# A change to a kernel

A Trainium2 kernel in Tile. Each change is traced through the code before it is run; then its result is given, and at the end why.

## The inputs

From the reference program:

~~~python
D_MODEL = 1024
BATCH = 1
SEQ = 1024
DEPTH = 1
MEM_LEN = 256
EPS = 1e-6
GLA_HEADS = 4
GLA_DK = 64
GLA_DV = 128
GLA_RANK = 16
GLA_TAU = 16.0
GLA_CHUNK = 64
SWA_HEADS = 8
SWA_KV_HEADS = 2
SWA_DH = 64
WINDOW = 128
REL_BUCKETS = 32
REL_MAX_DIST = 128
CROSS_HEADS = 4
CROSS_DH = D_MODEL // CROSS_HEADS
D_FF = 2816
CONV_WIDTH = 3
GLA_KW = GLA_HEADS * GLA_DK
GLA_VW = GLA_HEADS * GLA_DV
SWA_QW = SWA_HEADS * SWA_DH
SWA_KVW = SWA_KV_HEADS * SWA_DH
D_MIX = GLA_VW + SWA_QW
IN_SPLITS = (GLA_KW, GLA_KW, GLA_VW, GLA_VW, GLA_RANK, SWA_QW, SWA_KVW, SWA_KVW)
D_IN = 2320
kernel_name = "hybrid_gla_swa_parallel_heads"
_drawn_inputs = setup_inputs
def setup_inputs(seed: int = 0) -> dict:
    key = jax.random.key(seed)
    ks = jax.random.split(key, 24)
    f32 = jnp.float32
    def nrm(k, shape, scale):
        return jax.random.normal(k, shape, f32) * scale
    def gain(k, shape):
        return 1.0 + 0.02 * jax.random.normal(k, shape, f32)
    return {
        "x": nrm(ks[0], (BATCH, SEQ, D_MODEL), 1.0),
        "mem": nrm(ks[1], (BATCH, MEM_LEN, D_MODEL), 1.0),
        "norm_mix": gain(ks[2], (DEPTH, D_MODEL)),
        "w_in": nrm(ks[3], (DEPTH, D_MODEL, D_IN), D_MODEL ** -0.5),
        "w_alpha": nrm(ks[4], (DEPTH, GLA_RANK, GLA_KW), GLA_RANK ** -0.5),
        "b_alpha": nrm(ks[5], (DEPTH, GLA_KW), 0.1),
        "gla_gain": gain(ks[6], (DEPTH, GLA_DV)),
        "rel_bias": nrm(ks[7], (REL_BUCKETS, SWA_HEADS), 0.5),
        "sinks": nrm(ks[8], (DEPTH, SWA_HEADS), 0.5),
        "w_out": nrm(ks[9], (DEPTH, D_MIX, D_MODEL), D_MIX ** -0.5),
        "norm_cross": gain(ks[10], (DEPTH, D_MODEL)),
        "norm_mem": gain(ks[11], (DEPTH, D_MODEL)),
        "w_q_c": nrm(ks[12], (DEPTH, D_MODEL, D_MODEL), D_MODEL ** -0.5),
        "w_k_c": nrm(ks[13], (DEPTH, D_MODEL, D_MODEL), D_MODEL ** -0.5),
        "w_v_c": nrm(ks[14], (DEPTH, D_MODEL, D_MODEL), D_MODEL ** -0.5),
        "w_o_c": nrm(ks[15], (DEPTH, D_MODEL, D_MODEL), D_MODEL ** -0.5),
        "norm_ffn": gain(ks[16], (DEPTH, D_MODEL)),
        "w_up": nrm(ks[17], (DEPTH, D_MODEL, 2 * D_FF), D_MODEL ** -0.5),
        "conv_w": nrm(ks[18], (DEPTH, CONV_WIDTH, 2 * D_FF), CONV_WIDTH ** -0.5),
        "conv_b": nrm(ks[19], (DEPTH, 2 * D_FF), 0.01),
        "w_down": nrm(ks[20], (DEPTH, D_FF, D_MODEL), D_FF ** -0.5),
        "norm_final": gain(ks[21], (D_MODEL,)),
    }
def setup_inputs(seed=0):
    import zlib
    import numpy as np
    out = dict(_drawn_inputs(seed))
    spreads = {}
    factors = {'norm_mix': 3.032,
     'b_alpha': 2.792,
     'gla_gain': 6.208,
     'sinks': 28.939,
     'norm_cross': 8.0,
     'norm_mem': 8.0,
     'norm_ffn': 12.017,
     'conv_b': 24.029,
     'norm_final': 7.523}
    for name, (base, spread) in spreads.items():
        noise = np.random.default_rng([zlib.crc32(name.encode()), seed]).standard_normal(out[name].shape)
        drawn = base * np.exp(spread * noise) if base else spread * noise
        out[name] = __import__('jax').numpy.asarray(drawn.astype(out[name].dtype))
    for name, factor in factors.items():
        out[name] = (out[name] * factor).astype(out[name].dtype)
    return out
~~~

## The kernel

This version passes the check below. Parts that the changes do not touch are left out, as marked.

~~~python
# ... lines 1 to 3 stand in the diff
import concourse.bass as bass
import concourse.tile as tile
from concourse import mybir
from concourse.masks import make_identity
F32 = mybir.dt.float32
F32R = mybir.dt.float32r
BF16 = mybir.dt.bfloat16
I32 = mybir.dt.int32
AF = mybir.ActivationFunctionType
ALU = mybir.AluOpType
PSUM = bass.MemoryType.PSUM
DRAM = bass.MemoryType.DRAM
P = 128
T = 1024
D = 1024
NT = T // P
NK = D // P
MEM = 256
DFF = 2816
NJ = DFF // P
EPS = 1e-6
BUCKETS = 32
NREL = 383
NW = 6
NPLAIN = 3
# ... lines 29 to 31 left out
def rel_onehot():
    m = np.zeros((BUCKETS + 1, NREL), np.float32)
    for i in range(NREL):
# ... lines 35 to 37 left out
        elif n < 16:
# ... lines 39 to 43 left out
class Layer:
    def __init__(self, ctx, tc, a, out):
        self.tc, self.nc, self.a, self.out = tc, tc.nc, a, out
        e = ctx.enter_context
        self.const = e(tc.tile_pool(name="const", bufs=1))
        self.tiny = e(tc.tile_pool(name="tiny", bufs=3))
        self.dram = e(tc.tile_pool(name="dram", bufs=1, space=DRAM))
# ... lines 51 to 55 left out
    def pool(self, name, side="left"):
        with self.tc.tile_pool(name=name, bufs=1, side=side, reuse_waits="tile") as p:
            yield lambda tag, shape=(P, T), dt=F32, bufs=1: p.tile(list(shape), dt, name=self.name(tag), tag=tag,
                                                                  bufs=bufs)
    def wslot(self, s, shape=(P, NK, P)):
        return self.wnew("w", shape, F32R, NW)
    def stage(self, shape=(P, NK, P)):
        return self.wnew("st", shape, F32, 3)
    def small(self, s, shape, dt=F32, bufs=3):
        return self.tiny.tile(list(shape), dt, name=self.name(s), tag=s, bufs=bufs)
    def bc_tile(self, s):
        return self.const.tile([P, T], F32, name=self.name(s), tag="bc", bufs=1)
    @contextmanager
    def banks(self, **roles):
# ... lines 70 to 72 left out
    def bank(self, role):
        return self.psum.tile([P, 512], F32, name=self.name("ps" + role), tag=role, bufs=self.roles[role])
    def split(self, src, hi, lo, gain=None):
        nc = self.nc
        if gain is None:
            h = nc.scalar.copy(out=hi, in_=src)
            l = nc.vector.tensor_tensor(out=lo, in0=src, in1=hi.bitcast(F32), op=ALU.subtract)
        else:
            h = nc.scalar.mul(out=hi, in_=src, mul=gain)
            l = nc.vector.scalar_tensor_tensor(out=lo, in0=src, scalar=gain, in1=hi.bitcast(F32),
                                               op0=ALU.mult, op1=ALU.subtract)
        return h, l
    def load(self, pieces, shape=(P, NK, P), alloc=None, parts=1, gains=None):
        st = self.fetch(pieces, shape)
# ... lines 87 to 90 left out
        hi, lo = alloc("wh", shape), alloc("wl", shape)
# ... lines 92 to 95 left out
    def fetch(self, pieces, shape=(P, NK, P)):
        st = self.stage(shape)
        for dst, src in pieces:
# ... lines 99 to 103 left out
    def load_cols(self, w, c0, gains=None):
        return self.load(self.columns(w, c0), gains=gains)
    def mm3(self, out, lh, ll, rh, rl, start, stop):
        mm = self.nc.tensor.matmul
        mm(out, lhsT=lh, rhs=rh, start=start, stop=False)
        mm(out, lhsT=lh, rhs=rl, start=False, stop=False)
        mm(out, lhsT=ll, rhs=rh, start=False, stop=stop)
    def proj_t(self, w, act, evac, order=range(NK), role="F"):
        hi, lo = w
        order = list(order)
        for h in range(2):
            ps = self.bank(role)
            for k in order:
                xh, xl = act(k, h)
                self.mm3(ps, hi[:, k], lo[:, k], xh, xl, k == order[0], k == order[-1])
            evac(slice(512 * h, 512 * h + 512), ps)
    @staticmethod
    def whole(tiles):
        return lambda k, h: tuple(t[:, 512 * h:512 * h + 512] for t in tiles[k])
    def rsqrt(self, dst, ssq, n, width):
        nc = self.nc
        for f in self.rsqrt_steps(dst, ssq, n, width):
            f()
    def rsqrt_steps(self, dst, ssq, n, width):
        nc = self.nc
        v = self.small("rs_v", [P, 8])[:, :width]
        t = self.small("rs_t", [P, 8])[:, :width]
        y = self.small("rs_y", [P, 8])[:, :width]
        def guess():
            nc.vector.tensor_scalar(out=v, in0=ssq, scalar1=1.0 / n, scalar2=EPS, op0=ALU.mult, op1=ALU.add)
            nc.scalar.activation(out=t, in_=v, func=AF.Ln)
            nc.scalar.activation(out=y, in_=t, func=AF.Exp, scale=-0.5)
        def newton():
            nc.vector.tensor_tensor(out=t, in0=y, in1=y, op=ALU.mult)
            nc.vector.tensor_tensor(out=t, in0=t, in1=v, op=ALU.mult)
            nc.vector.tensor_scalar(out=t, in0=t, scalar1=-0.5, scalar2=1.5, op0=ALU.mult, op1=ALU.add)
            nc.vector.tensor_tensor(out=dst, in0=y, in1=t, op=ALU.mult)
        return guess, newton
    def sumsq(self, src, acc, n):
        junk = self.const.tile([P, T], BF16, name=self.name("junk"), tag="junk", bufs=1)
        self.nc.scalar.activation(out=junk[:, :n], in_=src, func=AF.Square, accum_out=acc)
    def broadcast_rows(self, cols, bc, halves=(0, 1), role="O"):
        nc = self.nc
        for h in halves:
            ps = self.bank(role)
            for i in range(4):
# ... lines 150 to 155 stand in the diff
        for i in range(NT):
            nc.tensor.matmul(ps[:, i:i + 1], lhsT=sq[:, i * P:(i + 1) * P], rhs=self.ones[:, 0:1],
                             start=True, stop=True)
        r = self.small("rstd", [P, NT])
        self.rsqrt(r, ps[:, :NT], D, NT)
        return r
    def act_set(self, s, after):
        with self.tc.issue_after(after.ins):
            self.nc.scalar.preload_act_table_set(s)
    def constants(self):
        nc, a, const = self.nc, self.a, self.const
        nc.scalar.preload_act_table_set(EXP_LN)
        self.ident = const.tile([P, P], F32, name="ident")
        make_identity(nc, self.ident)
        self.ones = const.tile([P, P], F32, name="ones")
        nc.vector.memset(self.ones, 1.0)
        rows = [("norm_mix", a["norm_mix"], 8), ("norm_mem", a["norm_mem"], 8), ("norm_cross", a["norm_cross"], 8),
                ("norm_ffn", a["norm_ffn"], 8), ("gla_gain", a["gla_gain"], 1), ("conv_b", a["conv_b"], 44),
                ("cw0", a["conv_w"][:, 0], 44), ("cw1", a["conv_w"][:, 1], 44), ("cw2", a["conv_w"][:, 2], 44)]
        self.vec = const.tile([P, 2 * P], F32, name="vec")
        self.col = {}
        self.vec_rows = rows
        self.vec_at = 0
    def vectors(self, group, new, queue):
        nc, base = self.nc, self.vec_at
        v = new("vrows", [P, P], bufs=2)
        at = 0
        for nm, src, n in group:
            queue.dma_start(out=v[at:at + n, :], in_=src.rearrange("o (n p) -> (o n) p", p=P))
            self.col[nm] = base + at
            at += n
        ps = self.bank("O")
        nc.tensor.transpose(ps[:, :at], v[:at, :], self.ident[:at, :at])
        nc.vector.tensor_copy(out=self.vec[:, base:base + at], in_=ps[:, :at])
        self.vec_at += at
# ... lines 191 to 202 left out
    def v(self, nm, i=0):
        c = self.col[nm] + i
        return self.vec[:, c:c + 1]
    def swa_bias(self, new):
# ... lines 207 to 212 left out
        ps = self.bank("O")
# ... lines 214 to 216 left out
        line = self.dram.tile([8, NREL], F32, name="line")
# ... lines 218 to 223 left out
        src = skew[:, 127:127 + P * (NREL - 1)].rearrange("h (q i) -> q h i", i=NREL - 1)
# ... lines 225 to 229 left out
        ps = self.bank("O")
# ... lines 231 to 238 left out
    def memory_rows(self):
        nc, a = self.nc, self.a
        rows = []
# ... lines 242 to 253 left out
    def memory_transposed(self, rows, new):
        nc = self.nc
        parts = [[new("wg", [P, 3, MEM], F32R, 8) for _ in range(2)] for _ in range(3)]
# ... lines 257 to 267 left out
    def memory_parts(self, new):
# ... lines 269 to 273 left out
        weights, banks, keys = {}, [], []
        def room():
            return new("la", [P, 2, 512], F32R, 2)
# ... lines 277 to 285 left out
        def prepare(n):
            if n < 8:
                c, k = 2 * (n // 4), 2 * (n % 4)
                shape, pieces = (P, 2, 512), [(lambda t: t, wv[:, k:k + 2, 256 * c:256 * c + 512])]
            else:
                shape, pieces = (P, NK, P), self.columns(a["w_k_c"][0], (n - 8) * P)
# ... lines 292 to 332 left out
        for k, (hi, lo) in enumerate(self.x):
# ... lines 334 to 353 left out
    def row_tile(self, i, weights, evac, role="F"):
        n, hs, ls = weights
        ps = self.bank(role)
# ... lines 357 to 365 left out
        def evac(i, ps):
            r = self.rstd[:, i:i + 1]
            nc.scalar.mul(out=self.ga[:, i], in_=ps[:, 0:16], mul=r)
            for d, c in ((self.sv, 16), (self.gva, 144)):
                nc.vector.tensor_scalar(out=d[:, i], in0=ps[:, c:c + P], scalar1=r, scalar2=None, op0=ALU.mult)
# ... lines 371 to 386 left out
        st = [load_weights(0, 3), load_weights(3, 6)]
# ... lines 388 to 391 left out
        self.rstd = self.const.tile([P, NT], F32, name="rstd_x")
# ... lines 393 to 411 left out
        with self.tc.manual_schedule(engines={e.PE, e.DVE, e.Activation}):
# ... lines 413 to 440 left out
        def evac(i, ps):
            self.nc.vector.tensor_scalar(out=self.gvb[i // 2][:, i % 2], in0=ps[:, :n],
                                         scalar1=self.rstd[:, i:i + 1], scalar2=None, op0=ALU.mult)
        ps = [self.bank(r) for r in "FFS"]
# ... lines 445 to 462 left out
        for _ in self.cols_parts(t, w, scale):
# ... lines 464 to 466 left out
        hi, lo = w
# ... lines 468 to 479 left out
        for tiles, tag, c0, n, scale in ((self.gk, "gk", 256, 2, 1.0), (self.gq, "gq", 0, 2, 0.125),
                                         (self.gr, "gr", 1024, 4, 1.0)):
# ... lines 482 to 488 left out
        self.sq = []
# ... lines 490 to 502 left out
        nc.scalar.copy(out=wal, in_=wf)
# ... lines 504 to 510 left out
        at = new("prob", [96, T], F32R, 4)
        halves = [slice(0, 512), slice(512, 1024)]
# ... lines 513 to 556 left out
        nc.scalar.copy(out=self.ke[:, g].rearrange("p i c -> p (i c)"), in_=pk)
# ... lines 558 to 566 left out
        parts = self.cols_gla(keep)
# ... lines 568 to 592 left out
        def parts(*which):
            for n in which:
                out[n] = multiply(n)
# ... lines 596 to 604 left out
        with self.tc.manual_schedule(engines={mybir.EngineType.DVE, mybir.EngineType.Activation}):
# ... lines 606 to 678 left out
        ps = [self.bank("S").rearrange("p (q t v) -> p q t v", q=2, t=2) for _ in range(2)]
# ... lines 680 to 687 left out
    def gla_states(self, i, state, ps, new, between=None):
# ... lines 689 to 717 left out
        mm = self.nc.tensor.matmul
# ... lines 719 to 733 left out
    def gla_norm(self, po, new, after=None):
# ... lines 735 to 768 left out
        sl = slice((i % 4) * P, (i % 4 + 2) * P)
# ... lines 770 to 772 left out
    def swa(self, new, fill):
        nc = self.nc
        self.ow_d = self.dram.tile([2, 2, 2, P, T], F32, name="ow_d")
        with self.tc.manual_schedule(engines={mybir.EngineType.PE}):
            probs, last = self.swa_softmax(0, new)
            for b in range(NT):
                done = probs
                if b < NT - 1:
                    probs, last = self.swa_softmax(b + 1, new)
# ... lines 782 to 790 left out
    def swa_softmax(self, b, new):
# ... lines 792 to 795 left out
        ps = [[self.bank("S").rearrange("p (t k) -> p t k", t=2) for _ in range(2)] for _ in range(2)]
# ... lines 797 to 803 left out
        for u in range(2):
# ... lines 805 to 813 left out
            us = slice(4 * u, 4 * u + 4)
# ... lines 815 to 817 left out
            for n in range(4):
                last = nc.scalar.activation(out=prob[:, n, :nk], in_=prob[:, n, :nk], func=AF.Exp,
# ... lines 820 to 822 left out
            last = nc.scalar.activation(out=es, in_=es, func=AF.Exp)
# ... lines 824 to 843 left out
    def swa_values(self, b, pts, new):
# ... lines 845 to 854 left out
        for s, t in enumerate(ow):
            for u in range(2):
                dst = self.ow_d[s, u, b // 4].rearrange("p (t q) -> p t q", t=2)[:, :, (b % 4) * P:(b % 4 + 1) * P]
                src = t[:, 256 * u:256 * u + 256].bitcast(F32).rearrange("p (t q) -> p t q", t=2)
                nc.gpsimd.dma_start(out=dst, in_=src)
    def swa_mix(self):
        for h in range(2):
            for u in range(2):
                hi, lo = (self.xnew("x", [P, 2, 512], F32R, 16) for _ in range(2))
# ... lines 864 to 868 left out
    def mix_out(self, new, hcnew):
        nc, a = self.nc, self.a
        w = a["w_out"][0]
        self.h1_d = self.dram.tile([NK, P, T], F32, name="h1_d")
        self.hc = []
        ss = self.bc_tile("ss")
        for j in range(NK):
            c = slice(j * P, (j + 1) * P)
            pieces = [(lambda t: t[:, 0:4], w[0:512, c].rearrange("(kt p) c -> p kt c", p=P))]
            for g in range(2):
                pieces.append((lambda t, g=g: t[64 * g:64 * g + 64, 4:8],
                               w[512 + 256 * g:768 + 256 * g, c].rearrange("(kt p) c -> p kt c", p=64)))
            if j % 2 == 0:
                self.hc.append(self.act_pair(hcnew))
            def evac(sl, ps, j=j):
                res = new("res", [P, 512], bufs=3)
                nc.gpsimd.dma_start(out=res, in_=self.xt_d[j, :, sl])
                hi, lo = self.hc[j // 2][sl.start // 512]
                self.add_residual(ps, res, ss[:, sl], j == 0, hi[:, j % 2], lo[:, j % 2], self.v("norm_cross", j), new)
                nc.gpsimd.dma_start(out=self.h1_d[j, :, sl], in_=res)
            with self.tc.issue_after(self.turned.ins), self.tc.issue_after(self.scaled.ins):
                self.proj_t(self.load(pieces), lambda k, h: self.mix[k, h], evac, order=(4, 5, 6, 7, 0, 1, 2, 3))
        self.ss_cross = ss
    @staticmethod
    def act_pair(new):
        return [Layer.act_part(new, h) for h in range(2)]
    @staticmethod
    def act_part(new, h):
        return tuple(new(f"act{h}", [P, 2, 512], F32R, 8) for _ in range(2))
    @staticmethod
    def paired(acts):
        return lambda k, h: tuple(t[:, k % 2] for t in acts[k // 2][h])
    def add_residual(self, ps, res, ss, first, hi, lo, gain, new):
        nc = self.nc
        nc.vector.tensor_tensor(out=res, in0=ps, in1=res, op=ALU.add)
        if hi is not None:
            self.split(res, hi, lo, gain)
        if first:
            nc.scalar.activation(out=ss, in_=res, func=AF.Square)
        else:
# ... lines 909 to 915 stand in the diff
        self.oc = []
        act = self.paired(self.hc)
        for h in range(4):
            q = [(new("q", dt=F32R, bufs=8), new("q", dt=F32R, bufs=8)) for _ in range(2)]
            kt = new("kv", [P, 2, 2, MEM], F32R, 4)
            vm = new("kv", [P, 2, 2, MEM], F32R, 4)
            nc.sync.dma_start(out=kt.bitcast(F32).rearrange("p s d m -> p (s d m)"), in_=self.k_d[h])
            nc.sync.dma_start(out=vm.bitcast(F32).rearrange("p s d m -> p (s d m)"), in_=self.v_d[h])
            for d in range(2):
                def evac(sl, ps, d=d):
                    self.split(ps, q[d][0][:, sl], q[d][1][:, sl])
                self.proj_t(self.load_cols(a["w_q_c"][0], (2 * h + d) * P), act, evac)
                if h == d == 0:
                    rc = self.rstd_of_sum(self.ss_cross)
# ... lines 930 to 936 stand in the diff
                    for i in range(2):
                        tk = slice((2 * g + i) * P, (2 * g + i + 1) * P)
                        for d in range(2):
                            self.mm3(ps[:, i], q[d][0][:, tk], q[d][1][:, tk], kt[:, 0, d], kt[:, 1, d],
                                     d == 0, d == 1)
                    mx = self.small("cmx", [P, 2])
                    nc.vector.tensor_reduce(out=mx, in_=ps, axis=mybir.AxisListType.X, op=ALU.max)
                    nc.vector.tensor_tensor(out=mx, in0=mx, in1=nrs[:, 2 * g:2 * g + 2], op=ALU.mult)
                    pr = cpnew("cp", [P, 2, MEM], bufs=3)
                    den = self.small("cden", [P, 2])
                    for i in range(2):
                        nc.scalar.activation(out=pr[:, i], in_=ps[:, i], func=AF.Exp, bias=mx[:, i:i + 1],
                                             scale=rs[:, 2 * g + i:2 * g + i + 1], accum_out=den[:, i:i + 1])
                    nc.vector.reciprocal(out=den, in_=den)
                    for i in range(2):
                        nc.vector.tensor_scalar(out=pr[:, i], in0=pr[:, i], scalar1=den[:, i:i + 1], scalar2=None,
                                                op0=ALU.mult)
                    pt = self.bank("T").rearrange("p (k q) -> p k q", k=2)
                    for k in range(2):
                        for i in range(2):
# ... lines 957 to 1015 stand in the diff
        self.s = [[] for _ in range(4)]
        for q in range(4):
            x0, x1 = self.h2[q], self.h2[4 + q]
            tt(out=x1[:, t1], in0=x0[:, t1], in1=x1[:, t1], op=ALU.add)
            tt(out=x0[:, t1], in0=x0[:, t0], in1=x0[:, t1], op=ALU.subtract)
            tt(out=x0[:, t0], in0=x1[:, t1], in1=x0[:, t0], op=ALU.subtract)
            tt(out=x1[:, t0], in0=x1[:, t0], in1=x0[:, t0], op=ALU.subtract)
            for n, t in enumerate((x1[:, t1], x0[:, t0], x0[:, t1], x1[:, t0])):
                self.s[n].append(t)
    def ffn_split_sums(self, hcnew, which):
        for n, half in which:
            parts = [self.act_part(hcnew, half) for _ in range(2)]
            dst = [(t[0][:, q], t[1][:, q]) for t in parts for q in range(2)]
            for src, (hi, lo) in zip(self.s[n - 1], dst):
                self.split(src, hi, lo)
            self.s[n - 1] = dst
# ... lines 1032 to 1061 stand in the diff
        tt(out=g[:, hi4], in0=g[:, hi4], in1=v[:, hi4], op=ALU.subtract)
        t3, t2 = parts(v, lambda: wnew("wx", [P, NK, P], F32R, 2))
        t1, t4 = parts(g, lambda: self.wslot("w"))
        return b11, b21, b22, t1, t2, t3, t4
    def up_winograd(self, j, weights, new, xnew):
        nc = self.nc
        tt = nc.vector.tensor_tensor
        b11, b21, b22, t1, t2, t3, t4 = weights
        s1, s2, s3, s4 = self.s
        def product(ps, b, a, first):
            for q in range(4):
                for n, (l, r) in enumerate(((0, 0), (0, 1), (1, 0))):
                    nc.tensor.matmul(ps, lhsT=b[l][:, q], rhs=a[q][r], start=first and q == 0 and n == 0,
                                     stop=first and q == 3 and n == 2, skip_group_check=not first)
        ug, uv = new("uy", bufs=4), new("uy", bufs=4)
        v1, u2, u3 = (xnew("c", [P, 512], bufs=4) for _ in range(3))
        p1, p6, p5 = (self.bank("FS"[j % 2]) for _ in range(3))
        t0, t1s = slice(0, 512), slice(512, 1024)
        product(p1, b11, self.ab[0, 0], True)
        nc.scalar.copy(out=v1, in_=p1)
        product(p6, t2, s2, True)
        tt(out=u2, in0=p6, in1=v1, op=ALU.add)
        product(p1, b21, self.ab[0, 1], False)
        nc.scalar.copy(out=ug[:, t0], in_=p1)
        product(p6, t3, s3, False)
        tt(out=u3, in0=p6, in1=v1, op=ALU.add)
        product(p5, t1, s1, True)
        tt(out=uv[:, t1s], in0=p5, in1=u3, op=ALU.add)
        product(p1, t4, self.ab[1, 1], True)
        tt(out=ug[:, t1s], in0=p1, in1=u3, op=ALU.add)
        product(p5, b22, s4, False)
        tt(out=uv[:, t0], in0=p5, in1=u2, op=ALU.add)
        return ug, uv
    def conv(self, u, j, new):
# ... lines 1096 to 1098 left out
        for s, nm in ((1, "cw1"), (2, "cw0")):
            nc.vector.scalar_tensor_tensor(out=y[:, s:], in0=u[:, :T - s], scalar=self.v(nm, j), in1=y[:, s:],
                                           op0=ALU.mult, op1=ALU.add)
        return y
    def ffn_up(self, j, us, new):
        nc = self.nc
        yg = self.conv(us[0], j, new)
        yv = self.conv(us[1], NJ + j, new)
        last = nc.scalar.activation(out=yg, in_=yg, func=AF.Silu)
        nc.vector.tensor_tensor(out=yg, in0=yg, in1=yv, op=ALU.mult)
        nc.gpsimd.dma_start(out=self.g_d[j], in_=yg)
        return last
    def down_loads(self, pre, hcnew):
        nc, n = self.nc, NJ // 2
        slots = iter([lambda: pre("pre", [P, 2, 512], F32, 6)] * 6 + [lambda: hcnew("act0", [P, 2, 512], F32, 8)] * 8 +
                     [lambda: hcnew("act1", [P, 2, 512], F32, 8)] * 8 +
                     [lambda: self.dnew("res", [P, 2, 512], F32, 17)] * 17)
        a = {(h, kh): [None] * n for h in range(2) for kh in range(2)}
        b = {(kh, c): [None] * n for kh in range(2) for c in range(2)}
        def fetch(x, key, k, tile, count):
            x[key][k:k + count] = [tile[:, q] for q in range(count)]
            if x is a:
                src = self.g_d[n * key[1] + k:n * key[1] + k + count, :, 512 * key[0]:512 * key[0] + 512]
                src = src.rearrange("k p t -> p k t")
            else:
                src = self.a["w_down"][0, (n * key[0] + k) * P:(n * key[0] + k + count) * P,
# ... lines 1125 to 1139 left out
    def ffn_down(self, pre, hcnew):
        nc, n = self.nc, NJ // 2
        tt = nc.vector.tensor_tensor
        sub, add, mult = ALU.subtract, ALU.add, ALU.mult
        a, b, blocks, ends, stream = self.down_loads(pre, hcnew)
        a11, a12, a21, a22 = a[0, 0], a[0, 1], a[1, 0], a[1, 1]
        b11, b12, b21, b22 = b[0, 0], b[0, 1], b[1, 0], b[1, 1]
# ... lines 1147 to 1152 left out
        def operand(src, new=None):
# ... lines 1154 to 1159 left out
        def product(ps, left, right, first, before=(), later=(), ops=(), tail=1, end=None):
            lows = {}
            def step(i, k, g, w):
                tk = slice(i * P, (i + 1) * P)
                for m, (l, r) in enumerate(((0, 0), (0, 1), (1, 0))):
                    nc.tensor.matmul(ps[i], lhsT=g[:, l, tk], rhs=w[:, r], start=first and k == 0 and m == 0,
                                     stop=first and k == n - 1 and m == 2, skip_group_check=not first)
            ops, later = list(ops), list(later)
            srcs = [None] * len(ops)
            def more(k):
                while len(srcs) <= min(k + 1, n - 1):
                    srcs.append((left(len(srcs)), right(len(srcs))))
                if len(ops) <= k < n:
                    new = pre if tail > 3 and k == n - 1 else None
                    ops.append(tuple(operand(t, new) for t in srcs[k]))
                    lows[k] = self.low
            more(0)
            for f in before:
                f()
            more(AHEAD - 1)
            for k in range(n):
                if k < n - tail:
                    for i in range(4):
                        step(i, k, *ops[k])
                elif k == n - tail:
                    for q in range(k, n):
                        more(q)
                    if end:
                        for f in later:
                            f()
                        end(lambda i: [step(i, q, *ops[q]) for q in range(n - tail, n)])
                        break
                    for i in range(4):
                        for q in range(k, n):
                            step(i, q, *ops[q])
                more(k + AHEAD)
                cut = len(later) // (n - k) if k < n - 1 else len(later)
                for f in later[:cut]:
                    f()
                later = later[cut:]
            return lows
# ... lines 1201 to 1229 left out
        def finish(t, r, done, dc, todo, tc, queue=nc.gpsimd):
# ... lines 1231 to 1233 left out
            def two():
                sl = slice(512 * tc, 512 * tc + 512)
# ... lines 1236 to 1273 left out
        def s1(k):
# ... lines 1275 to 1279 left out
        late = [half_row(c12[i], c11[i], i, 0) for i in range(4)]
        y = [self.bank(r) for r in "FSFS"]
        product(y, s1, lambda k: b11[k], True, done)
        def t2(k):
# ... lines 1284 to 1290 left out
        before = [snapshot(x[i], c22[i], 4 + i, 1) for i in range(4)]
# ... lines 1292 to 1298 left out
        def s4(k):
# ... lines 1300 to 1306 left out
        def end(bank):
            with self.tc.manual_schedule(engines={mybir.EngineType.PE, mybir.EngineType.DVE,
# ... lines 1309 to 1311 left out
                rows = [finish(i, factors[i][0], c11[i], 0, c12[i], 1, nc.scalar if i == 3 else nc.gpsimd)
                        for i in range(4)]
                for i in range(4):
# ... lines 1315 to 1320 left out
                    rows[i][0]()
                rows[3][1]()
        product(y, s4, lambda k: b22[k], False, [half_row(x[i], c21[i], 4 + i, 0) for i in range(4)], later, tail=4,
                end=end)
    def run(self):
        self.mix = {}
        wstack, psums = ExitStack(), ExitStack()
        self.wnew = wstack.enter_context(self.pool("wpool", "right"))
        xs = ExitStack()
        with xs:
            self.xnew = xs.enter_context(self.pool("xpool", "right"))
            with self.pool("keep") as keep:
                psums.enter_context(self.banks(F=2, S=4, O=2))
# ... lines 1334 to 1341 left out
                    self.gla_gates(keep, new)
                    self.cols_swa(new)
                    self.save_x(new)
                    self.gate_silu(self.swa(new, self.swa_fill(keep)))
                    first = self.row_weights([(640, 384)], range(4))
                with self.pool("p2") as new, self.tc.manual_schedule(engines={mybir.EngineType.PE}):
                    n, hs, ls = self.row_weights([(640, 384)], range(4, NK), lambda s, sh: new("wg", sh, F32R, 8))
                    rows = self.memory_rows()
                    self.rows_b(new, (n, first[1] + hs, first[2] + ls), self.memory_transposed(rows, new))
                    prepare, multiply = self.memory_parts(new)
                    xs.close()
                    self.xnew = xs.enter_context(self.pool("mix", "right"))
                    self.gla(new, prepare, multiply)
            hcs, o8s = ExitStack(), ExitStack()
            hcs.enter_context(self.pool("shift"))("shift", [P, 304])
            hcnew = hcs.enter_context(self.pool("hc"))
            o8 = o8s.enter_context(self.pool("o8"))
            with self.pool("p3") as new:
                self.mix_out(new, hcnew)
# ... lines 1361 to 1379 stand in the diff
                            self.ffn_sums()
                        silu = self.ffn_up(j - 1, us, new)
                        us = self.up_plain(weights, new)
                    self.ffn_split_sums(hcnew, ((2, 0), (1, 0)))
                    weights = self.up_weights(NPLAIN, wnew)
                    self.ffn_split_sums(hcnew, ((3, 1), (4, 1)))
                    silu = self.ffn_up(NPLAIN - 1, us, new)
                pre = pres.enter_context(self.pool("pre"))
                with self.pool("xy") as xnew:
                    for j in range(NPLAIN, NJ):
                        if j > NPLAIN:
                            weights = self.up_weights(j, wnew)
                        us = self.up_winograd(j, weights, new, xnew)
                        if j == NJ - 1:
                            down = self.ffn_down(pre, hcnew)
                            next(down)
                        silu = self.ffn_up(j, us, new)
            self.act_set(EXP_LN, silu)
            with wstack, hcs, pres, self.pool("res") as self.dnew:
                list(down)
_INS = ["x", "mem", "norm_mix", "w_in", "w_alpha", "b_alpha", "gla_gain", "rel_bias", "sinks", "w_out",
        "norm_cross", "norm_mem", "w_q_c", "w_k_c", "w_v_c", "w_o_c", "norm_ffn", "w_up", "conv_w", "conv_b",
        "w_down", "norm_final"]
def build(shapes):
    import concourse.bacc as bacc
    nc = bacc.Bacc("TRN2", target_bir_lowering=False, num_devices=1, dynamic_dma_scratch_size=1024)
    a = {n: nc.dram_tensor(f"in_{n}_dram", s, F32, kind="ExternalInput").ap() for n, s in shapes.items()}
    out = nc.dram_tensor("out_0_dram", (1, T, D), F32, kind="ExternalOutput").ap()
    with tile.TileContext(nc) as tc, ExitStack() as ctx:
        Layer(ctx, tc, a, out).run()
    return nc
def kernel(**inputs):
    from concourse.bass_utils import run_bass_kernel_spmd
    arrays = {n: np.ascontiguousarray(inputs[n]) for n in _INS}
    arrays["onehot"] = rel_onehot()
    nc = build({n: v.shape for n, v in arrays.items()})
    r = run_bass_kernel_spmd(nc, [{f"in_{n}_dram": v for n, v in arrays.items()}], core_ids=[0])
    return r.results[0]["out_0_dram"]
~~~

## The check

Each version is built for the chip and then run in the instruction-level simulator with its race detector on. The run must end, and the outputs must be finite and agree with the reference within bounds. A version can fail by a data race, a semaphore race, a deadlock, NaN or inf, wrong values, a read of memory that it has not written, or a refusal by the build. The simulator fills memory that was never written with NaN and refuses most reads of bytes that still belong to an earlier tile. Tile gives a tile its slot at its first write; tiles of one tag take their slots in the order in which the code first writes them, while other ready work may be reordered; a deadlock over slots is found when the kernel is built.

## Change 1, to the kernel above

~~~diff
--- before.py
+++ after.py
@@ -1,3 +1,4 @@
+import itertools
 import math
 from contextlib import ExitStack, contextmanager
 import numpy as np
@@ -150,6 +151,13 @@
                 nc.tensor.matmul(ps[:, i * P:(i + 1) * P], rhs=self.ident, start=True, stop=True,
                                  lhsT=cols[:, 4 * h + i:4 * h + i + 1].to_broadcast([P, P]))
             nc.scalar.copy(out=bc[:, 512 * h:512 * h + 512], in_=ps)
+    def rstd_half(self, r, sq, half):
+        ps = self.bank("O")
+        for i in range(4 * half, 4 * half + 4):
+            self.nc.tensor.matmul(ps[:, i:i + 1], lhsT=sq[:, i * P:(i + 1) * P], rhs=self.ones[:, 0:1],
+                                  start=True, stop=True)
+        sl = slice(4 * half, 4 * half + 4)
+        self.rsqrt(r[:, sl], ps[:, sl], D, 4)
     def rstd_of_sum(self, sq):
         nc = self.nc
         ps = self.bank("O")
@@ -909,7 +917,63 @@
             sq = new("sq", [P, 512], bufs=2)
             nc.scalar.activation(out=sq, in_=res, func=AF.Square)
             nc.vector.tensor_tensor(out=ss, in0=ss, in1=sq, op=ALU.add)
-    def cross(self, new, cpnew, o8):
+    def out_operands(self, new, hcnew):
+        tt = self.nc.vector.tensor_tensor
+        t0, t1 = slice(0, 512), slice(512, 1024)
+        x0, x1 = self.oc[:4], self.oc[4:]
+        self.wo = {n: [None] * 4 for n in ("a11", "a12", "a22", "s1", "s2", "s3", "s4")}
+        def pair(n, q):
+            if n in ("a11", "a12"):
+                return tuple(hcnew("act0", [P, 2, 512], F32R, 8) for _ in range(2))
+            if n in ("a22", "s3"):
+                return tuple(hcnew("act1", [P, 2, 512], F32R, 8) for _ in range(2))
+            tag, bufs = ("kv", 4) if n == "s4" else ("q", 8)
+            return tuple(new(tag, [P, 2, 512], F32R, bufs) for _ in range(2))
+        def split(n, q, tiles, sl):
+            hi, lo = pair(n, q)
+            for i in range(2):
+                self.split(tiles[q + i][:, sl], hi[:, i], lo[:, i])
+                self.wo[n][q + i] = (hi[:, i], lo[:, i])
+        def sums(q, out, x, y, op):
+            for i in (q, q + 1):
+                tt(out=out(i), in0=x(i), in1=y(i), op=op)
+        a11, a21 = (lambda i: x0[i][:, t0]), (lambda i: x0[i][:, t1])
+        a12, a22 = (lambda i: x1[i][:, t0]), (lambda i: x1[i][:, t1])
+        def combine(q, late):
+            sums(q, a22, a21, a22, ALU.add)
+            yield
+            sums(q, a21, a11, a21, ALU.subtract)
+            sums(q, a11, a22, a11, ALU.subtract)
+            yield
+            split("s2", q, x0, t0)
+            yield
+            split("s3", q, x0, t1)
+            yield
+            sums(q, a12, a12, a11, ALU.subtract)
+            yield
+            if late:
+                split("s1", 0, x1, t1)
+                split("s1", 2, x1, t1)
+            split("s4", q, x1, t0)
+            yield
+        def early():
+            for q in (0, 2):
+                split("a11", q, x0, t0)
+                yield
+            split("a12", 0, x1, t0)
+            yield
+            split("a22", 0, x1, t1)
+            yield
+            yield from combine(0, False)
+        def middle():
+            split("a12", 2, x1, t0)
+            yield
+        def late():
+            split("a22", 2, x1, t1)
+            yield
+            yield from combine(2, True)
+        return early, middle, late
+    def cross(self, new, cpnew, o8, hcnew):
         nc, a = self.nc, self.a
         rs = self.small("rs16", [P, NT], bufs=1)
         nrs = self.small("nrs16", [P, NT], bufs=1)
@@ -930,7 +994,15 @@
                     nc.vector.tensor_scalar(out=rs, in0=rc, scalar1=1.0 / 16, scalar2=None, op0=ALU.mult)
                     nc.vector.tensor_scalar(out=nrs, in0=rc, scalar1=-1.0 / 16, scalar2=None, op0=ALU.mult)
             oc = [o8("o8", bufs=8) for _ in range(2)]
+            side = iter(())
+            if h == 3:
+                self.oc += oc
+                early, middle, late = self.out_operands(new, hcnew)
+                side = early()
             for n in range(2):
+                if h == 3 and n == 1:
+                    weights = self.out_weights(0, new)
+                    side = itertools.chain(side, middle())
                 pth, ptl = new("pt", [P, 2, 512], F32R, 4), new("pt", [P, 2, 512], F32R, 4)
                 for g in range(2 * n, 2 * n + 2):
                     ps = self.bank("S").rearrange("p (i k) -> p i k", i=2)
@@ -957,59 +1029,132 @@
                             nc.tensor.transpose(pt[:, k, i * P:(i + 1) * P], pr[:, i, k * P:(k + 1) * P], self.ident)
                     sl = slice(256 * (g % 2), 256 * (g % 2) + 256)
                     self.split(pt, pth[:, :, sl], ptl[:, :, sl])
+                    for _ in range(4):
+                        next(side, None)
                 for d in range(2):
                     ps = self.bank("O")
                     c = slice(P * d, P * d + P)
                     for k in range(2):
                         self.mm3(ps, vm[:, 0, k, c], vm[:, 1, k, c], pth[:, k], ptl[:, k], k == 0, k == 1)
                     nc.scalar.copy(out=oc[d][:, 512 * n:512 * n + 512], in_=ps)
-            self.oc += oc
-    def cross_out(self, new, sqnew, o8, hcnew):
-        nc, a = self.nc, self.a
-        sp = []
-        for t, (tag, bufs) in zip(self.oc, [("q", 8)] * 4 + [("kv", 4)] * 2 + [("pt", 4)] * 2):
-            hi, lo = new(tag, dt=F32R, bufs=bufs), new(tag, dt=F32R, bufs=bufs)
-            self.split(t, hi, lo)
-            sp.append((hi, lo))
+            if h < 3:
+                self.oc += oc
+        for _ in itertools.chain(side, late()):
+            pass
+        return weights
+    def out_weights(self, j, new):
+        def room(tag, shape, dt, bufs):
+            return new("pt", [P, 2, 512], F32R, 4).rearrange("p a c -> p (a c)").rearrange("p (k c) -> p k c", c=P)
+        def halves():
+            t = room(None, None, None, None)
+            return iter((t[:, 0:4], t[:, 4:8]))
+        return self.block_weights(self.a["w_o_c"][0], 2 * j * P, (2 * j + 1) * P, room, halves)
+    def out_pair(self, j, weights, h, tmp, role, order, between):
+        nc = self.nc
+        tt, mm = nc.vector.tensor_tensor, nc.tensor.matmul
+        b11, b21, b22, w1, w2, w3, w4 = weights
+        left = dict(zip("1234567", (b11, b21, b22, w4, w1, w2, w3)))
+        right = dict(zip("1234567", (self.wo[n] for n in ("a11", "a12", "s4", "a22", "s1", "s2", "s3"))))
+        banks = [self.bank(role) for _ in range(3)]
+        at = dict(zip(order, (0, 1, 0, 2, 0, 2, 0) if j == 0 else (0, 1, 2, 0, 1, 2, 0)))
+        t0, t1 = slice(0, 512), slice(512, 1024)
+        v1, u2, s5 = (tmp("c", [P, 512], bufs=3) for _ in range(3))
+        def product(n):
+            ps = banks[at[n]]
+            new = n in "1456"
+            for q in range(4):
+                for i, (l, r) in enumerate(((0, 0), (0, 1), (1, 0))):
+                    mm(ps, lhsT=left[n][l][:, q], rhs=right[n][q][r], start=new and q == 0 and i == 0,
+                       stop=new and q == 3 and i == 2, skip_group_check=not new)
+            return ps
+        def out(i, sl, ps, u=None):
+            x = h[i][:, sl]
+            if u is not None:
+                tt(out=u, in0=ps, in1=u, op=ALU.add)
+                ps = u
+            tt(out=x, in0=ps, in1=x, op=ALU.add)
+            if (i, j) == (0, 0):
+                nc.scalar.activation(out=self.ss[:, sl], in_=x, func=AF.Square)
+            else:
+                sq = tmp("sq", [P, 512], bufs=1)
+                nc.scalar.activation(out=sq, in_=x, func=AF.Square)
+                tt(out=self.ss[:, sl], in0=self.ss[:, sl], in1=sq, op=ALU.add)
+        for n in order:
+            ps = product(n)
+            if n == "1":
+                nc.scalar.copy(out=v1, in_=ps)
+            elif n == "2":
+                out(0, t0, ps)
+            elif n == "3":
+                out(1, t0, ps, u2)
+            elif n == "5":
+                nc.scalar.copy(out=s5, in_=ps)
+            elif n == "6":
+                tt(out=u2, in0=ps, in1=v1, op=ALU.add)
+            elif n == "7":
+                tt(out=v1, in0=ps, in1=v1, op=ALU.add)
+                out(1, t1, v1, s5)
+                if j == 0:
+                    out(0, t1, banks[at["4"]], v1)
+            elif j:
+                out(0, t1, ps, v1)
+            next(between, None)
+    def out_rows(self, tile, half, tmp):
+        nc = self.nc
+        ps = self.bank("T")
+        for i in range(4):
+            nc.tensor.transpose(ps[:, i * P:(i + 1) * P], self.h2[tile][:, (4 * half + i) * P:(4 * half + i + 1) * P],
+                                self.ident)
+        t = tmp("h2r", [P, 4, P], bufs=2)
+        nc.scalar.copy(out=t, in_=ps)
+        nc.gpsimd.dma_start(out=self.h2_d[4 * half:4 * half + 4, :, tile * P:(tile + 1) * P].rearrange("i p c -> p i c"),
+                            in_=t)
+    def cross_out(self, new, tmp, o8, weights, bc):
         self.h2 = []
-        self.u = []
         self.h2_d = self.dram.tile([NT, P, T], F32, name="h2_d")
-        ss = self.bc_tile("ss")
-        for j in range(NK):
-            h1 = o8("o8", bufs=8)
-            nc.sync.dma_start(out=h1, in_=self.h1_d[j])
-            if j % 2 == 0:
-                self.u.append(self.act_pair(hcnew))
-            def evac(sl, ps, j=j, h1=h1):
-                hi, lo = self.u[j // 2][sl.start // 512]
-                self.add_residual(ps, h1[:, sl], ss[:, sl], j == 0, hi[:, j % 2], lo[:, j % 2], self.v("norm_ffn", j),
-                                  sqnew)
-            self.proj_t(self.load_cols(a["w_o_c"][0], j * P), self.whole(sp), evac)
-            self.h2.append(h1)
-            for g in range(2):
-                ps = self.bank("T")
-                for i in range(4):
-                    nc.tensor.transpose(ps[:, i * P:(i + 1) * P], h1[:, (4 * g + i) * P:(4 * g + i + 1) * P], self.ident)
-                t = sqnew("h2r", [P, 4, P], bufs=2)
-                nc.scalar.copy(out=t, in_=ps)
-                nc.gpsimd.dma_start(out=self.h2_d[4 * g:4 * g + 4, :, j * P:(j + 1) * P].rearrange("i p c -> p i c"),
-                                    in_=t)
-        self.rf = self.rstd_of_sum(ss)
-    def ffn_norm(self, anew):
+        self.ss = self.bc_tile("ss")
+        rf = self.small("rstd", [P, NT])
+        last = NK // 2 - 1
+        def rows(*which):
+            for tile, half in which:
+                self.out_rows(tile, half, tmp)
+                yield
+        for j in range(last + 1):
+            for _ in range(2):
+                self.h2.append(o8("o8", bufs=8))
+                self.nc.sync.dma_start(out=self.h2[-1], in_=self.h1_d[len(self.h2) - 1])
+            n = 2 * j - 2
+            between = rows(*[(n, 0), (n, 1), (n + 1, 0), (n + 1, 1)] if 0 < j < last else [])
+            self.out_pair(j, weights, self.h2[2 * j:], tmp, "FS"[j % 2], "1426573" if j == 0 else "1652734", between)
+            if j < last:
+                weights = self.out_weights(j + 1, new)
+        n = 2 * last - 2
+        for _ in rows((n, 0), (n, 1), (n + 1, 0), (n + 1, 1)):
+            pass
+        self.rstd_half(rf, self.ss, 0)
+        for _ in rows((n + 2, 0), (n + 3, 0), (n + 3, 1)):
+            pass
+        self.broadcast_rows(rf, bc, (0,), role="S")
+        for _ in rows((n + 2, 1)):
+            pass
+        self.rstd_half(rf, self.ss, 1)
+        self.broadcast_rows(rf, bc, (1,), role="F")
+    def ffn_norm(self, anew, hcnew, bc):
         self.ab = {}
-        for h, kh in ((1, 0), (1, 1), (0, 0), (0, 1)):
+        for h, kh in ((0, 0), (0, 1), (1, 0), (1, 1)):
             sl = slice(512 * h, 512 * h + 512)
-            blk = None
-            if (h, kh) != (1, 0):
+            if (h, kh) == (1, 0):
+                parts = [self.act_part(hcnew, 1) for _ in range(2)]
+                self.ab[h, kh] = [(t[0][:, q], t[1][:, q]) for t in parts for q in range(2)]
+            else:
                 blk = anew("a", [P, 4, 512], F32R, 6), anew("a", [P, 4, 512], F32R, 6)
                 self.ab[h, kh] = [(blk[0][:, q], blk[1][:, q]) for q in range(4)]
             for q in range(4):
                 k = 4 * kh + q
                 x = self.h2[k][:, sl]
-                self.nc.vector.scalar_tensor_tensor(out=x, in0=x, scalar=self.v("norm_ffn", k), in1=self.bc[:, sl],
+                self.nc.vector.scalar_tensor_tensor(out=x, in0=x, scalar=self.v("norm_ffn", k), in1=bc[:, sl],
                                                     op0=ALU.mult, op1=ALU.mult)
-                if blk:
-                    self.split(x, *self.ab[h, kh][q])
+                self.split(x, *self.ab[h, kh][q])
     def ffn_sums(self):
         tt = self.nc.vector.tensor_tensor
         t0, t1 = slice(0, 512), slice(512, 1024)
@@ -1032,30 +1177,34 @@
     def plain_weights(self, j):
         return [self.load_cols(self.a["w_up"][0], c0) for c0 in (j * P, DFF + j * P)]
     def up_plain(self, w, new):
-        act = self.paired(self.u)
         us = [new("uy", bufs=4) for _ in range(2)]
         for h in range(2):
-            for (wh, wl), u, role in zip(w, us, "FS"):
-                ps = self.bank(role)
-                for k in range(NK):
-                    self.mm3(ps, wh[:, k], wl[:, k], *act(k, h), k == 0, k == NK - 1)
-                sl = slice(512 * h, 512 * h + 512)
-                self.nc.vector.tensor_tensor(out=u[:, sl], in0=ps, in1=self.bc[:, sl], op=ALU.mult)
+            banks = [self.bank(role) for role in "FS"]
+            for k in range(NK):
+                for (wh, wl), ps in zip(w, banks):
+                    self.mm3(ps, wh[:, k], wl[:, k], *self.ab[h, k // 4][k % 4], k == 0, k == NK - 1)
+            for u, ps in zip(us, banks):
+                self.nc.scalar.copy(out=u[:, 512 * h:512 * h + 512], in_=ps)
         return us
     def up_weights(self, j, wnew):
+        def halves():
+            return iter([wnew("w2", [P, 4, P], F32R, 4) for _ in range(2)])
+        return self.block_weights(self.a["w_up"][0], j * P, DFF + j * P, wnew, halves)
+    def block_weights(self, w, cg, cv, wnew, halves):
         nc = self.nc
         tt = nc.vector.tensor_tensor
-        src = self.a["w_up"][0].rearrange("(kt p) c -> p kt c", p=P)
+        src = w.rearrange("(kt p) c -> p kt c", p=P)
         g, v = self.stage(), self.stage()
-        nc.sync.dma_start(out=g, in_=src[:, :, j * P:(j + 1) * P])
-        nc.sync.dma_start(out=v, in_=src[:, :, DFF + j * P:DFF + (j + 1) * P])
+        nc.sync.dma_start(out=g, in_=src[:, :, cg:cg + P])
+        nc.sync.dma_start(out=v, in_=src[:, :, cv:cv + P])
         def parts(t, slot):
             hi, lo = slot(), slot()
             self.split(t, hi, lo)
             return [(hi[:, c:c + 4], lo[:, c:c + 4]) for c in range(0, t.shape[1], 4)]
         lo4, hi4 = slice(0, 4), slice(4, 8)
         b11, b21 = parts(g, lambda: self.wslot("w"))
-        b22, = parts(v[:, hi4], lambda: wnew("w2", [P, 4, P], F32R, 4))
+        b22 = halves()
+        b22, = parts(v[:, hi4], lambda: next(b22))
         tt(out=g[:, lo4], in0=v[:, lo4], in1=g[:, lo4], op=ALU.subtract)
         tt(out=v[:, lo4], in0=v[:, hi4], in1=v[:, lo4], op=ALU.subtract)
         tt(out=v[:, hi4], in0=v[:, hi4], in1=g[:, lo4], op=ALU.subtract)
@@ -1361,19 +1510,22 @@
         self.g_d = self.dram.tile([NJ, P, T], F32, name="g_d")
         psums.close()
         with self.banks(F=3, S=3, T=1, O=1):
+            sqs = ExitStack()
             with self.pool("p4", "right") as new:
                 with self.pool("cp") as cpnew:
-                    self.cross(new, cpnew, o8)
-                with self.pool("sq") as sqnew:
-                    self.cross_out(new, sqnew, o8, hcnew)
+                    weights = self.cross(new, cpnew, o8, hcnew)
+                sqnew = sqs.enter_context(self.pool("sq"))
+                bc = sqnew("bc")
+                with self.tc.manual_schedule(engines={mybir.EngineType.PE}):
+                    self.cross_out(new, sqnew, o8, weights, bc)
             pres = ExitStack()
-            with self.pool("a", "right") as anew, self.pool("u", "right") as new, \
-                    self.pool("wx", "right") as wnew:
+            with self.pool("a", "right") as anew, self.pool("u", "right") as new, ExitStack() as wxs:
                 with o8s:
-                    self.bc = self.bc_tile("rbf")
-                    self.broadcast_rows(self.rf, self.bc, role="T")
-                    us = self.up_plain(self.plain_weights(0), new)
-                    self.ffn_norm(anew)
+                    weights = self.plain_weights(0)
+                    with sqs:
+                        self.ffn_norm(anew, hcnew, bc)
+                    wnew = wxs.enter_context(self.pool("wx", "right"))
+                    us = self.up_plain(weights, new)
                     for j in range(1, NPLAIN):
                         weights = self.plain_weights(j)
                         if j == 1:
~~~

### Trace

**1. Hunks in order.**
- Import: `itertools` is added.
- `rstd_half`: takes one "O" bank, four ones-matmuls, and writes four columns of `r`.
- `out_operands`: new tiles under "act0", "act1" (8 each), "q" (8) and "kv" (4), with in-place sums on `self.oc`.
- `cross`: steps a `side` generator during `h == 3` and calls `out_weights(0, new)` at `n == 1`.
- `out_weights`: puts weight tiles under tag "pt" (4 bufs) and "w" (6).
- `out_pair`: seven products over three banks, with residual and `self.ss` updates.
- `out_rows`, `cross_out`: pair loop, "T" bank transposes, DMA stores to `h2_d`, halves of the rstd and broadcast.
- `ffn_norm`, `up_plain`: activations now come from `self.ab`, already scaled by `bc`.
- `block_weights`: shared form of the old `up_weights`.
- `run`: pools "sq" and "wx" have new lifetimes.

**2. Are the oc halves written before `out_operands` reads them?** `x0` is `oc[0..3]` and `x1` is `oc[4..7]`, where 6 and 7 belong to h = 3. `early()` uses only `x1[0..1]`, which are h = 2's tiles. `middle()` reads `x1[2..3][:, t0]`. It is chained at `n == 1`, after the n = 0 loop wrote `oc[d][:, 0:512]`. `late()` reads t1 after the n = 1 loop. Each read follows its write.

**3. In-place sums.** For q = 0, `a22` becomes a21+a22 only after the raw `a22` split; `a21` becomes a11-a21; `a11` becomes s1-a11; `a12` becomes a12-s2. The unchanged `ffn_sums` uses the same four steps. For q = 2, the raw a12 and a22 are split in `middle()` and at the head of `late()`, ahead of `combine(2, True)`. The algebra holds.

**4. Slots of "act", "q" and "kv".** a11 and a12 use 8 "act0"; a22 and s3 use 8 "act1". These replace `self.hc`, last read by h = 3's projections, which precede `early()`. s2 takes four "q" slots, those of h = 2; s1 takes four, those of h = 3, in `late()`. s4 takes h = 2's two "kv" slots early and h = 3's two late. Every predecessor has had its last reader, so these tags close.

**5. Slots of "pt".** Each n takes two: `pth, ptl = new("pt", [P, 2, 512], F32R, 4), new("pt", ...)`. One `out_weights` call takes:
- `halves()` calls `room` once and cuts that tile into two halves for b22: one tile.
- `t3, t2 = parts(v, lambda: wnew("wx", ...))` runs `hi, lo = slot(), slot()` with `wnew` being `room`: two tiles.

That makes three, W1 to W3, all under "pt" in the same `new` pool. `block_weights` is a plain function, so its splits are issued at the call.

**6. Do W1 to W3 fit beside the probabilities?** At h = 3, n = 1 the code runs `weights = self.out_weights(0, new)` before the new `pth, ptl`. Number the slots 0 to 3, with h = 2, n = 1 holding 0 and 1, and h = 3, n = 0 holding 2 and 3.
- W1 (b22) takes slot 0 and W2 takes slot 1, once h = 2's value products end.
- W3 takes 2 or 3, once h = 3, n = 0's value products end.
- `pth` of n = 1 takes the one remaining slot.
- `ptl` of n = 1 needs a fifth tile; all four slots hold W1, W2, W3 and `pth`.

Which can be released first? `pth` is read by `mm3(ps, vm..., pth[:, k], ptl[:, k], ...)`, whose second matmul needs `ptl`. W1 is read by product "3", and W2 and W3 by products "6" and "7", all in `out_pair(0, ...)`.

**7. Could those products run before `ptl`?** Product "6" contracts `self.wo["s2"][q]` for q = 0..3. Its q = 2, 3 entries come from `combine(2, True)`, which reads `x1[2..3][:, t1]`. These are `oc[6]` and `oc[7]`, filled by the n = 1 value products, which read `ptl`. Products "7" (s3) and "3" (s4) depend on the same tiles. So `ptl` waits for a weight tile's release, that release waits for products on `oc[6..7]`, and those wait for `ptl`. First writes of one tag follow code order, so W3 cannot be moved behind `ptl`. Five live tiles need four slots: a closed cycle independent of timing.

**8. Does "w" add a further cycle?** One block takes four "w" of `NW = 6`, after h = 3's projections have used theirs. The next block needs four: two are left over, and two more come as pair 0's products finish. That closes.

**9. `out_pair`, banks for j = 0.** Order "1426573" maps to banks 0, 1, 0, 2, 0, 2, 0. Product 2 continues bank 0 (P1+P2), 5 restarts it, 3 continues it (P5+P3), and 7 continues bank 2 (P6+P7). The Trainium skill on PSUM states that a matmul without `first_mm` adds where the bit is set. Each restart comes in code after the bank's reader. The sums match `up_winograd`.

**10. `self.ss` for j = 0.** `out(0, t0, ps)` writes `ss[:, t0]` by Square. At "7" the code runs `out(1, t1, v1, s5)` before `out(0, t1, banks[at["4"]], v1)`. With (i, j) = (1, 0) the else branch reads `self.ss[:, sl]` in t1, which nothing has written in this tile. Tag "bc" has one slot, so those bytes are from `mix_out`'s "ss". That is a second certain fault, a read of another tile's data. The later Square would also overwrite tile 1's contribution. It shows only in a run.

**11. Remaining places.** In `ffn_norm`, `ab[1, 0]` takes four "act1" and the other three blocks take six "a". `ffn_split_sums` then takes four "act0" for each of s2 and s1, eight in all, which fits. It also takes four "act1" for each of s3 and s4: the first four follow the finished `out_pair` operands, while the last four reuse `ab[1, 0]`'s place only after the plain products. The "sq" pool closes inside `with o8s`, in stack order. Its growth is about 8 KiB on the left side; the total cannot be formed from the printed lines.

**12. Weighing.** Two faults are certain. The "pt" cycle is met first, since slot deadlocks are found at build; the `ss` read would need the simulator to run. The forecast is a deadlock over the "pt" slots, with a space refusal as the unsummed rival and the stale `ss` read as the next in line.

Verdict before the run: it deadlocks (chance of passing: 2 in 100).

### Result

The version deadlocked.

~~~text
DeadlockException: Deadlock detected!
Tile pt911_5379 (needed by I-5409, InstTensorTensor from kernel.py::80) is waiting for a slot of tag 'pt' of pool 'p4' (bufs=4); all of that tag's slots are held by pt905_5363, pt906_5370, pt907_5371, pt910_5378.
Tile o8962_5660 (needed by I-5661, InstDMACopy from kernel.py::1125) is waiting for a slot of tag 'o8' of pool 'o8' (bufs=8); all of that tag's slots are held by o8781_4661, o8782_4662, o8827_4947, o8828_4948, o8873_5233, o8874_5234, o8943_5524, o8944_5526.
Tile psT925_5447 (needed by I-5448, InstMatmult from kernel.py::1029) is waiting for a slot of tag 'T' of pool 'psum711' (bufs=1); all of that tag's slots are held by psT916_5403.
Tile st983_5810 (needed by I-5812, InstDMACopy from kernel.py::1199) is waiting for a slot of tag 'st' of pool 'wpool' (bufs=3); all of that tag's slots are held by st953_5637, st954_5638, st982_5809.
If the tiles on a line above must be live at the same time, raise bufs= for their tag or give some of them another tag.
  line 1567, in kernel: nc = build({n: v.shape for n, v in arrays.items()})
  line 1560, in build: with tile.TileContext(nc) as tc, ExitStack() as ctx:
~~~

## Trying a fix

Steps 6 and 7 found this cycle: pt905, pt906 and pt907 are W1 to W3, pt910 is the last `pth`, and pt911 is the waiting `ptl`. One cure is to have the weights first written after that pair. Step 10's stale `ss` read needs its own cure: Square must start each half.

~~~diff
--- before.py
+++ after.py
@@ -1002,5 +1002,4 @@
             for n in range(2):
                 if h == 3 and n == 1:
-                    weights = self.out_weights(0, new)
                     side = itertools.chain(side, middle())
                 pth, ptl = new("pt", [P, 2, 512], F32R, 4), new("pt", [P, 2, 512], F32R, 4)
@@ -1032,4 +1031,6 @@
                     for _ in range(4):
                         next(side, None)
+                if h == 3 and n == 1:
+                    weights = self.out_weights(0, new)
                 for d in range(2):
                     ps = self.bank("O")
@@ -1074,5 +1075,5 @@
                 ps = u
             tt(out=x, in0=ps, in1=x, op=ALU.add)
-            if (i, j) == (0, 0):
+            if j == 0 and (i == 0) == (sl == t0):
                 nc.scalar.activation(out=self.ss[:, sl], in_=x, func=AF.Square)
             else:
~~~

Both probability tiles now get slots before the weights. W1 and W2 reuse the n = 0 pair; W3 waits only for the n = 1 value products, which need no weight. For j = 0, Square initialises t0 from tile 0 and t1 from tile 1, and the other two contributions add. No bytes are added. The remaining risk is total space: p4, hc, o8, sq and wpool come to about 212 KiB before the constants, and a hidden later fault is possible. Chance of passing: 80 in 100.

The patched version passed the check.

The run confirms that the "pt" cycle is gone and that space suffices; the patched version was not run on a chip. It cures the fault by the order of first writes alone: W3 now waits for the n = 1 value products, where in the failing order it waited for those of n = 0. It gives up part of the prefetch: the weight block now comes after the last softmax loop in code, though still before its value products. The new Square condition passed along with the move, so no run tested it alone, and no run showed step 10's fault.

## Why change 1 failed

The check's rule decides the case: tiles of one tag are first written in code order, so a later tile cannot take a slot ahead of an earlier one. Before the change, `cross_out` took its "pt" tiles for `self.oc` only after all value products, so no release waited on a tile still to come.

A second fault is read from the code, and no run showed it alone: the first writer of each half of an accumulator must overwrite. Before the change, `add_residual` did so, as its `first` was `j == 0` for both halves.

On a chip. The build stops while the instructions are being ordered, so no program exists and nothing reaches a chip.

The trace in hindsight. The forecast was right. Steps 5 to 7 decided it, and their count holds: three weight tiles plus `pth` and `ptl` make five against four. Step 7 is loose on one operand: s3 is a11 minus a21, both taken from `x0`, so its values do not come from `oc[6]` and `oc[7]`; it depends on them only by order, as it is written in place over a21, which the sum into a22 must read first. The cycle stands without it, because product "6" also reads W2 and W3 and its s2 does need those tiles, and product "7" adds to the bank that product "6" starts. Step 11's growth recounts: the new "sq" pool holds 4 + 6 + 2 + 4 = 16 KiB against 8 before. Step 8 leans on the left-out body of `load`. Step 10's early read of `self.ss` was not reached by the failing build; the patched version removes it with `if j == 0 and (i == 0) == (sl == t0):`. The failing build stopped on slots, and the patched version passed, so no space refusal stood behind them.

To carry over. When a change prefetches tiles into a tag that a running loop still uses, count the tiles first written before the loop's last ones, and check whether the slots that the last ones need can be released without that loop's own output.
